# A change to a kernel

A Trainium2 kernel in raw Bass. Each change is traced through the code before it is run; then its result is given, and at the end why.

## The inputs

From the reference program:

~~~python
D_MODEL = 1024
BATCH = 1
SEQ = 256
DEPTH = 1
MOBA_HEADS = 8
MOBA_HEAD_DIM = 64
MOBA_BLOCK = 256
MOBA_TOPK = 3
MOBA_Q_CHUNK = 64
RG_WIDTH = D_MODEL
RG_BLOCKS = 16
RG_BLOCK_DIM = RG_WIDTH // RG_BLOCKS
RG_CONV = 4
RG_C = 8.0
RG_A_MIN = 0.9
RG_A_MAX = 0.999
DIFF_HEADS = 4
DIFF_HEAD_DIM = 64
DIFF_Q_BLOCK = 128
D_FF = 2816
FFN_CONV = 3
N_BRANCHES = 3
RMS_EPS = 1e-6
MOBA_WIDTH = MOBA_HEADS * MOBA_HEAD_DIM
DIFF_QK_WIDTH = DIFF_HEADS * 2 * DIFF_HEAD_DIM
DIFF_V_WIDTH = DIFF_HEADS * 2 * DIFF_HEAD_DIM
IN_WIDTHS = (MOBA_WIDTH, MOBA_WIDTH, MOBA_WIDTH, DIFF_QK_WIDTH, DIFF_QK_WIDTH, DIFF_V_WIDTH, RG_WIDTH, RG_WIDTH, N_BRANCHES * D_MODEL)
IN_COLS = sum(IN_WIDTHS)
_first_inputs = first_inputs
_narrow_inputs = first_inputs
DEPTH_2 = 2
POOL_WINDOWS = (2, 4, 8, 16)
N_POOL_GROUPS = 4
POOL_GROUP_DIM = D_MODEL // 16
POOL_WIDTH = N_POOL_GROUPS * POOL_GROUP_DIM
HEAD_DIM = 64
N_Q_HEADS = D_MODEL // 128
N_KV_HEADS = 2
GROUP = N_Q_HEADS // N_KV_HEADS
def setup_inputs(seed=0):
    out = dict(first_inputs(seed))
    for name, value in second_inputs(seed + 1).items():
        if name != "x":
            out[name + "_2"] = value
    return out
def setup_inputs(seed=0):
    import zlib
    import numpy as np
    out = dict(_drawn_inputs(seed))
    spreads = {}
    factors = {'pool_scale_2': 3.643, 'attn_sinks_2': 8.0}
    for name, (base, spread) in spreads.items():
        noise = np.random.default_rng([zlib.crc32(name.encode()), seed]).standard_normal(out[name].shape)
        drawn = base * np.exp(spread * noise) if base else spread * noise
        out[name] = jnp.asarray(drawn.astype(out[name].dtype))
    for name, factor in factors.items():
        out[name] = (out[name] * factor).astype(out[name].dtype)
    return out
~~~

## The kernel

This version passes the check below. Parts that the changes do not touch are left out, as marked.

~~~python
import math
from contextlib import ExitStack
import numpy as np
import concourse.bass as bass
from concourse import mybir
P = 128
S = 256
DM = 1024
KT = DM // P
HD = 64
FF = 2816
FT = FF // P
# ... lines 13 to 25 left out
def unit_table():
    units, start = [], {}
    def phase(name, array, tiles, parts):
        start[name] = len(units)
        for t in range(tiles):
            at = 0
            for n in parts:
                units.append((array, t, at, n))
# ... lines 34 to 45 left out
    return units, start
UNITS, START = unit_table()
# ... lines 48 to 65 left out
def constants():
# ... lines 67 to 74 left out
    for g, w in enumerate((2, 4, 8, 16)):
# ... lines 76 to 86 left out
def schedule():
# ... lines 88 to 90 left out
    b = START["win1"]
# ... lines 92 to 116 left out
    for l in range(LAYERS2):
        b = START[f"win2{l}"]
# ... lines 119 to 131 left out
    b = START["win1"]
    for i, name in enumerate(("prepare_scalars", "prepare_turns", "prepare_angles", "prepare_sines", "prepare_series",
# ... lines 134 to 140 left out
def build(nc, args, out):
# ... lines 142 to 144 left out
    with ctx:
# ... lines 146 to 169 left out
        tmp = sb("tmp", [P, 4, S])
        acc = sb("acc", [P, 2, S])
        stats = sb("stats", [P, 10])
        small = sb("small", [P, 96])
        with ExitStack() as one:
            u1 = sb("u1", [P, 72, S], stack=one)
        with ExitStack() as two:
            u2 = sb("u2", [P, 44, S], stack=two)
        fhi = sb("fhi", [P, FT, S], r32)
        flo = sb("flo", [P, FT, S], r32)
        dev = sb("dev", [P, KT, S])
# ... lines 181 to 206 left out
        square_sums, dev_sums, shift_sum = ps_misc[:, 0:2], ps_score[:, 0:2], ps_stat[:, 0:S]
# ... lines 208 to 221 left out
        squared, dve_squared, summed, rooted, inverted, spread = (
            sem(n) for n in ("squared", "dve_squared", "summed", "rooted", "inverted", "spread"))
        normed, x_hi, x_lo = sem("normed"), sem("x_hi"), sem("x_lo")
        res_new = sem("res_new")
        shift_ready, centred, dev_squared, scaled = (sem(n) for n in ("shift_ready", "centred", "dev_squared", "scaled"))
        added_q, added_d = sem("added_q"), sem("added_d")
# ... lines 228 to 234 left out
        branch_read, merged, m_hi, m_lo = sem("branch_read"), sem("merged"), sem("m_hi"), sem("m_lo")
# ... lines 236 to 243 left out
        def wait(eng, s, base, it=0, per=0):
            if isinstance(it, int):
                if base + it * per > 0:
                    eng.wait_ge(s, base + it * per)
            else:
                eng.wait_ge(s, it * per + base)
        def repeat(eng, name, count, per, body, peel_first=False):
            rounds = count // per
            lo, hi = (1 if peel_first else 0), rounds - 1
            n0 = START[name]
# ... lines 254 to 279 left out
        def tile(ten, t, it=0, per=0):
            return ten[:, t:t + 1, :] if isinstance(it, int) else ten[:, bass.ds(it * per + t, 1), :]
        def tap(cols, width, k, i, it):
            a = COLS[cols] + width * i + k
            return vec[:, a:a + 1] if isinstance(it, int) else vec[:, bass.ds(it * (6 * width) + a, 1)]
        def as_tile(ap):
            return ap.rearrange("p (o s) -> p o s", o=1)
# ... lines 287 to 301 left out
        results("wout1", KT, res_new)
        results("up1", UPT, conv_done)
        results("down1", KT, res_new)
        for l in range(LAYERS2):
            results(f"win2{l}", WIN2, copied)
            results(f"merge2{l}", MERGE2, branch_read)
            results(f"wout2{l}", KT, res_new)
            results(f"up2{l}", UPT, conv_done)
            results(f"down2{l}", KT, res_new)
        def bank_of(r):
            return unit_bank[r % 3]
        def down_bank(name, t):
            return unit_bank[(RESULT[name] + t % 2) % 3]
        def copies_before(l):
            return 7 * KT + WIN2 * l
        BRANCH_BASE = {0: 0, KT: MERGE1, 2 * KT: MERGE1 + MERGE2}
        def branch_bank(r, which, t):
            return unit_bank[r % 3][:, which * S:(which + 1) * S] if which < 2 else (ps_stat, ps_misc)[t % 2][:, S:2 * S]
        def branch_part(base, t, branch):
            if branch == 0:
                return merged_tile(base, t)
            return tmp[:, 2 * (t % 2) + branch - 1, :]
        def merged_tile(base, t):
            return u1[:, XR + t, :] if base == 0 else u2[:, 42 + t % 2, :]
        def gate_tile(l, branch, t):
            return u1[:, GATE1 + branch * KT + t, :] if l is None else u2[:, GATE2 + branch * KT + t, :]
        NORMS = ("mix", "ffn", "final", "ln10", "ln20", "ln11", "ln21")
        XIN = {n: KT * i for i, n in enumerate(NORMS)}
# ... lines 330 to 344 stand in the diff
                sp.dma_start(x[:, 2 * i:2 * i + 2, :], args["x"][:, 2 * i:2 * i + 2, :]).then_inc(load_x[i], 16)
            sp.dma_start(ident, args["const"][:, 0:P]).then_inc(load_ident, 16)
            sp.dma_start(vec[:], args["vec"]).then_inc(load_vec, 16)
            def load(n, it=0, per=0):
                array, t, first, blocks = UNITS[n]
                wait(sp, split_lo, n - RING + 1, it, per)
                tiles = per // len(DOWN_PARTS) if array.startswith("w_down") else per
                src = args[array][t:t + 1] if isinstance(it, int) else args[array][bass.ds(it * tiles + t, 1)]
                sp.dma_start(raw[:, n % RING, 0:blocks * P], src[:, :, first * P:(first + blocks) * P].rearrange(
                    "o p n -> (o p) n")).then_inc(arrived[n % RING], 16)
            def loads(name, count, per):
                repeat(sp, name, count, per, lambda n, i, it: load(n, it, per))
            for n in range(RING):
                load(n)
            sp.dma_start(const[:, P:], args["const"][:, P:]).then_inc(load_const, 16)
            sp.dma_start(ipos[:], args["positions"]).then_inc(load_pos, 16)
            sp.dma_start(rgw[:], args["rg_w"]).then_inc(load_rg, 16)
            sp.dma_start(poolw[:], args["pool_w"]).then_inc(load_rg, 16)
            for n in range(RING, WIN1 + MERGE1):
                load(n)
            loads("wout1", KT, 3)
            loads("up1", UPT, 6)
            loads("down1", DOWN, 6)
            for l in range(LAYERS2):
                for n in range(START[f"win2{l}"], START[f"merge2{l}"]):
                    load(n)
# ... lines 371 to 379 left out
        def _(pool):
# ... lines 381 to 387 left out
            def step_scores(j):
# ... lines 389 to 391 left out
                wait(pool, logits, j - 1)
                pool.tensor_scalar(table[:, j % 2, :], cst("alibi", 3 * P), 2.0 ** -slope, None, ALU.mult).then_inc(tabled, 1)
            def step_pool_sums(l):
                link(pool.memset(pads[:, :, :, 0:16], 0.0))
                pool.wait_ge(copied, copies_before(l) + 8)
                for i in range(3):
                    w = 2 ** i
                    link(pool.tensor_tensor(pads[:, i + 1, :, 2 * w - 1:16 + S], pads[:, i, :, 2 * w - 1:16 + S],
                                            pads[:, i, :, w - 1:16 + S - w], ALU.add))
                s16 = u2[64:128, 41, :]
                link(pool.tensor_tensor(s16, pads[64:128, 3, 1, 16:16 + S], pads[64:128, 3, 1, 8:8 + S], ALU.add))
                for g, (src, t) in enumerate(((pads[0:64, 1, 0, 16:16 + S], 0), (pads[64:128, 2, 0, 16:16 + S], 0),
# ... lines 404 to 407 left out
                    link(pool.tensor_tensor(dst, src, rc, ALU.mult))
                pool.tensor_tensor(u2[:, 39:41, :], u2[:, 39:41, :], pads[:, 0, :, 16:16 + S], ALU.subtract).then_inc(pooled, 1)
            def step_rg_input(t):
# ... lines 411 to 416 left out
                pool.tensor_scalar(u1[:, QA + t, :], u1[:, KC + t, :], 2.0, -1.0, ALU.mult, ALU.add).then_inc(rg_driven, 1)
# ... lines 418 to 425 left out
                        STEPS[name](*a)
            def ffn(f, name):
                def low(t, it=0):
                    wait(pool, f_hi, FT * f + t + 1, it, 3)
                    pool.tensor_tensor(tile(flo, t, it, 3), tile(fprod, t % 3), tile(fhi, t, it, 3).bitcast(f32), ALU.subtract) \
                        .then_inc(f_lo, 1)
                def body(n, i, it):
                    if i % 2 == 0:
                        return
                    p, t = FT * f + i // 2, i // 2
                    wait(pool, conv_done, KT + 2 * p + 2, it, 6)
                    wait(pool, gelued, p + 1, it, 3)
                    wait(pool, f_lo, p - 2, it, 3)
                    pool.tensor_tensor(tile(fprod, t % 3), tile(ugate, t % 3), tile(uval, t % 3), ALU.mult).then_inc(product, 1)
                    if t or not isinstance(it, int):
                        low(t - 1, it)
                repeat(pool, name, UPT, 6, body, peel_first=True)
                low(FT - 1)
            def merge(base, units):
                for t in range(KT):
                    m = merged_tile(base, t)
                    for branch in (2, 1):
                        done = units * t + (1 if units == 2 and branch == 2 else units)
                        pool.wait_ge(branch_read, BRANCH_BASE[base] + done)
                        ins = pool.tensor_tensor(m, m, branch_part(base, t, branch), ALU.add)
                        if branch == 1:
# ... lines 452 to 474 stand in the diff
                        pool.wait_ge(dev_squared, KT * (i + 1))
                    pool.tensor_tensor(dev[:, t, :], dev[:, t, :], mean_rows, ALU.add).then_inc(recentred, 1)
            for n in range(WIN1):
                steps(n)
            merge(0, 2)
            add_squares("ffn")
            ffn(0, "up1")
            add_squares("final")
            for l in range(LAYERS2):
                for n in range(START[f"win2{l}"], START[f"merge2{l}"]):
                    steps(n)
                merge(KT * (1 + l), 1)
                layer_norm(f"ln1{l}")
                ffn(1 + l, f"up2{l}")
                layer_norm(f"ln2{l}")
        @block.scalar
        def _(act):
            def hi_part(n, it=0, per=0):
                if n >= len(UNITS):
                    return
                blocks = UNITS[n][3]
                wait(act, arrived[n % RING], 16 * (n // RING + 1), it, 16 * per // RING)
                wait(act, unit_done, n - RING + 1, it, per)
                act.activation(whi[:, n % RING, 0:blocks * P], raw[:, n % RING, 0:blocks * P], ACT.Copy).then_inc(split_hi, 1)
            def norm_root(which, eps):
                if which in LNI:
                    act.wait_ge(mean_spread, LNI[which] + 1)
                    act.activation(mean_rows, spread_mean, ACT.Copy).then_inc(mean_copied, 1)
                    act.wait_ge(var_ready, LNI[which] + 1)
                    src, scale = statistic(VAR), 1.0
                else:
                    act.wait_ge(summed, SUM[which])
                    src, scale = square_sums, 1.0 / DM
                act.activation(statistic(DEVIATION), src, ACT.Sqrt, scale=scale, bias=eps_col(eps)).then_inc(rooted, 1)
# ... lines 509 to 515 left out
            def norm_affine(which, last):
                g, b = which[:3] + "_g" + which[3], which[:3] + "_b" + which[3]
                for t in range(KT):
                    act.wait_ge(scaled, KT * LNI[which] + t + 1)
                    if not last:
                        act.activation(xhi[:, t, :], dev[:, t, :], ACT.Identity, scale=col(g, t), bias=col(b, t)).then_inc(x_hi, 1)
                    act.activation(x[:, t, :], dev[:, t, :], ACT.Identity, scale=col(g, t), bias=col(b, t)).then_inc(normed, 1)
            def norm_hi(which, src):
                for t in range(KT):
                    act.wait_ge(normed, XIN[which] + t + 1)
                    act.activation(xhi[:, t, :], src[:, t, :], ACT.Copy).then_inc(x_hi, 1)
            for t in range(0, KT, 2):
                act.wait_ge(load_x[t // 2], 16)
                act.activation(dev[:, t, :], x[:, t, :], ACT.Square).then_inc(squared, 1)
# ... lines 530 to 532 left out
            norm_hi("mix", dev)
            hi_part(1)
            hi_part(2)
            def step_prepare_sines():
                act.wait_ge(angles, 1)
                act.activation(rope_cs[:, 1, :], tmp[:, 0, :], ACT.Sin).then_inc(sines, 1)
                act.activation(rope_cs[:, 0, :], tmp[:, 0, :], ACT.Sin, scale=0.5).then_inc(sines, 1)
# ... lines 540 to 550 left out
            def step_scores(j):
                act.wait_ge(logits, j + 1)
                s = j % 4
                for q, (a, b) in enumerate(((0, P), (P, 3 * P))):
# ... lines 555 to 561 left out
            def step_weights(w):
                act.wait_ge(turned, w + 1)
                wait(act, valued, w - 1)
                act.activation(probT[:, w % 2, :], ps_turn[:, 0:3 * P], ACT.Copy).then_inc(turn_read, 1)
            def step_values(w):
# ... lines 567 to 571 left out
                elif w < 12:
                    h = w - 8
                    act.activation(u1[:, KC + h, :], ps_out[:, 0:S], ACT.Square).then_inc(diff_sq, 1)
# ... lines 575 to 589 left out
            def step_rg_gates(t):
                u = MISC[("rg_gates", t)]
                act.wait_ge(misc_done, u + 1)
                wait(act, rg_in, t - 1)
                act.activation(tmp[:, t % 2, :], ps_misc[:, 0:S], ACT.Tanh, scale=0.5, bias=small[:, HBA + t:HBA + t + 1]).then_inc(rg_tanh, 1)
                act.activation(tmp[:, 2 + t % 2, :], ps_misc[:, S:2 * S], ACT.Tanh, scale=0.5, bias=small[:, HBX + t:HBX + t + 1]).then_inc(misc_read, 1)
                act.wait_ge(rg_tanh, 2 * t + 1)
                act.activation(u1[:, QA + t, :], tmp[:, t % 2, :], ACT.Tanh, scale=small[:, SP2 + t:SP2 + t + 1],
# ... lines 598 to 623 left out
            def steps(n, last):
# ... lines 625 to 627 left out
                    STEPS[name](*a)
                if n < last:
                    hi_part(n + 3)
                for name, *a in late:
                    if name in STEPS:
                        STEPS[name](*a)
            for n in range(WIN1):
                act.wait_ge(unit_done, n + 1)
                ps = bank_of(n)[:, 0:S]
                if 24 <= n < 32:
                    t = n - 24
                    act.activation(u1[:, XR + t, :], ps, ACT.Identity, scale=col("rg_conv", 5 * t + 3),
                                   bias=col("rg_conv", 5 * t + 4)).then_inc(conv_start, 1)
                elif n < 40:
                    act.activation(u1[:, n if n < 24 else RGATE + n - 32, :], ps, ACT.Copy).then_inc(copied, 1)
                else:
                    act.activation(u1[:, GATE1 + n - 40, :], ps, ACT.Tanh, scale=0.5,
                                   bias=small[:, HBG + n - 40:HBG + n - 39]).then_inc(copied, 1)
                steps(n, WIN1 - 1)
            def merge(first, per_tile, base):
                for t in range(KT + 1):
                    if t < KT:
                        for u in range(per_tile):
                            hi_part(first + per_tile * t + u + 2)
                    t -= 1
                    if t < 0:
                        continue
# ... lines 655 to 690 stand in the diff
                    act.activation(tile(fhi, t, it, 3), tile(fprod, t % 3), ACT.Copy).then_inc(f_hi, 1)
                def body(n, i, it):
                    hi_part(n + 2, it, 6)
                    p, r = FT * f + i // 2, (i // 2) % 3
                    wait(act, unit_done, n + 1, it, 6)
                    wait(act, product, p - 2, it, 3)
                    ps, dst = bank_of(RESULT[name] + i)[:, 0:S], (ugate, uval)[i % 2][:, r, :]
                    if silu:
                        act.activation(dst, ps, ACT.Copy, scale=tap(cols, 3, 2, i, it)).then_inc(conv_start, 1)
                    else:
                        act.activation(dst, ps, ACT.Identity, scale=tap(cols, 4, 2, i, it), bias=tap(cols, 4, 3, i, it)) \
                            .then_inc(conv_start, 1)
                    if i % 2:
                        wait(act, conv_done, KT + 2 * p + 1, it, 6)
                        act.activation(ugate[:, r, :], ugate[:, r, :], ACT.Silu if silu else ACT.Gelu_apprx_tanh).then_inc(gelued, 1)
                    elif i or not isinstance(it, int):
                        high(i // 2 - 1, it)
                repeat(act, name, UPT, 6, body, peel_first=True)
                high(FT - 1)
            wout(START["wout1"], "ffn")
            norm_root("ffn", RMS_EPS)
            norm_hi("ffn", dev)
            ffn(0, "up1", "ffn_1", False)
            down("down1", "final")
            norm_root("final", RMS_EPS)
            norm_hi("final", x)
            for l in range(LAYERS2):
                first = START[f"win2{l}"]
# ... lines 719 to 732 left out
                merge(START[f"merge2{l}"], 1, KT * (1 + l))
                wout(START[f"wout2{l}"], f"ln1{l}")
# ... lines 735 to 737 left out
                down(f"down2{l}", f"ln2{l}")
                norm_root(f"ln2{l}", LN_EPS)
                norm_affine(f"ln2{l}", l == LAYERS2 - 1)
        @block.tensor
        def _(pe):
            def product_of(ps, slot, block, hi, lo, first, last):
                w = slice(block * P, (block + 1) * P)
                pe.matmul(ps, whi[:, slot, w], hi, start=first, stop=False)
                pe.matmul(ps, whi[:, slot, w], lo, start=False, stop=False)
                return pe.matmul(ps, wlo[:, slot, w], hi, start=False, stop=last)
            def begin(n, result, it=0, per=0, rper=0):
                wait(pe, split_lo, n + 1, it, per)
                if result is not None and result >= 2:
                    ahead = 0 if isinstance(it, int) else rper
                    done, count = FREE[result - 2 + ahead]
                    wait(pe, done, count - ahead, it, rper)
            def plain(n, result, ps, it=0, per=0, rper=0, ready=None):
                begin(n, result, it, per, rper)
                for k in range(KT):
                    if ready is not None:
                        pe.wait_ge(ready[0], ready[1] + k + 1)
                    mm = product_of(ps, n % RING, k, xhi[:, k, :], xlo[:, k, :], k == 0, k == KT - 1)
                mm.then_inc(unit_done, 1)
            def token_sums(dst, sources):
                for h in range(2):
                    for i, (src, ready, count) in enumerate(sources):
                        if h == 0:
                            pe.wait_ge(ready, count)
                        mm = pe.matmul(dst[:, h:h + 1], src[:, h * P:(h + 1) * P], ones[:, 0:1], start=(i == 0),
                                       stop=(i == len(sources) - 1))
                return mm
            def spread_out(dst, i):
                return pe.matmul(dst, ones[:], diag[:, i, :], start=True, stop=True)
            def rms(which):
# ... lines 772 to 778 stand in the diff
            def layer_norm_shift(which):
                pe.wait_ge(res_new, RES[which] + 1)
# ... lines 781 to 789 stand in the diff
                pe.wait_ge(inverted, SUM[which])
                spread_out(spread_inverse, 1).then_inc(spread, 1)
            def step_turn_v(which, half):
                u = MISC[("turn_v", which, half)]
                pe.wait_ge(copied, 12 * (which + 1))
                wait(pe, misc_read, u)
                for t in range(4):
                    mm = pe.transpose(ps_misc[:, t * P:(t + 1) * P], u1[:, (VA, VC)[which] + t, half * P:(half + 1) * P], ident)
                mm.then_inc(misc_done, 1)
            def step_turn_v2(l):
                u = MISC[("turn_v2", l)]
                pe.wait_ge(copied, copies_before(l) + 2)
                wait(pe, misc_read, u)
                for half in range(NQT):
                    mm = pe.transpose(ps_misc[:, half * P:(half + 1) * P], u2[:, V2, half * P:(half + 1) * P], ident)
                mm.then_inc(misc_done, 1)
            def step_rope(l, i):
                u = MISC[("rope", l, i)]
                tile = K2 if i == 0 else Q2 + i - 1
                pe.wait_ge(copied, copies_before(l) + tile + 1)
                wait(pe, misc_read, u)
                pe.matmul(ps_misc[:, 0:S], swap, u2[:, tile, :], start=True, stop=True).then_inc(misc_done, 1)
            def step_scores(j):
                u, q, k, qp, kp, slope = head(j)
                if j < 16:
                    pe.wait_ge(copied, 12 if j < 8 else 24)
# ... lines 816 to 818 left out
                wait(pe, logits, j)
# ... lines 820 to 822 left out
            def step_weights(w):
                pe.wait_ge(weighted, w + 1)
                wait(pe, turn_read, w)
# ... lines 826 to 829 left out
            def step_values(w):
# ... lines 831 to 834 left out
                elif w < 12:
# ... lines 836 to 842 left out
                wait(pe, out_read, outs_before(w))
                pe.matmul(ps_out[off:off + m, 0:S], v[:, 0, c:c + m], probT[:, w % 2, 0:S], start=True, stop=False)
                pe.matmul(ps_out[off:off + m, P:S], v[:, 1, c:c + m], probT[:, w % 2, S:3 * P], start=False, stop=True).then_inc(valued, 1)
            def step_diff_stats():
                u = MISC[("diff_stats",)]
                wait(pe, misc_read, u)
# ... lines 849 to 856 left out
            def step_rg_gates(t):
# ... lines 858 to 861 left out
                wait(pe, misc_read, u)
# ... lines 863 to 866 left out
            def step_pool_mix(l):
                u = MISC[("pool_mix", l)]
                pe.wait_ge(pooled, l + 1)
                wait(pe, misc_read, u)
# ... lines 871 to 881 left out
            def merge(first, result, units, ready):
                n, r = first, result
                for t in range(KT):
                    for parts in units:
# ... lines 886 to 890 left out
                        for which, (y, blocks) in enumerate(parts):
# ... lines 892 to 897 left out
            def wout(name, base, which):
                for t in range(KT):
                    r = RESULT[name] + t
                    plain(START[name] + t, r, bank_of(r)[:, 0:S], ready=(m_lo, base) if t == 0 else None)
                    if t == 1 and which in LNI:
                        layer_norm_shift(which)
            def up(name, which):
                def body(n, i, it):
                    r = RESULT[name] + i
                    plain(n, r, bank_of(r)[:, 0:S], it, 6, 6, ready=(x_lo, XPART[which]) if i == 0 and isinstance(it, int) else None)
                repeat(pe, name, UPT, 6, body, peel_first=True)
            def down(name, f, which):
                def body(n, i, it):
# ... lines 911 to 913 left out
                    if t == 0 and isinstance(it, int):
                        pe.wait_ge(f_lo, FT * f + k0 + DOWN_PARTS[part])
                    for k in range(DOWN_PARTS[part]):
                        mm = product_of(down_bank(name, t)[:, 0:S], n % RING, k, fhi[:, k0 + k, :], flo[:, k0 + k, :],
                                        k0 + k == 0, k0 + k == FT - 1)
                    mm.then_inc(unit_done, 1)
                    if which in LNI and i == len(DOWN_PARTS) and isinstance(it, int) and it == 0:
# ... lines 921 to 929 left out
            merge(START["merge1"], RESULT["merge1"], [[(0, 4), (12, 4)], [(4, 8)]],
# ... lines 931 to 936 left out
            for l in range(LAYERS2):
                name = f"win2{l}"
                for i in range(WIN2):
                    r = RESULT[name] + i
                    plain(START[name] + i, r, bank_of(r)[:, 0:S], ready=(x_lo, XPART["ln20" if l else "final"]) if i == 0 else None)
                    steps(START[name] + i)
                merge(START[f"merge2{l}"], RESULT[f"merge2{l}"], [[(0, 2), (2, 4), (6, 2)]],
# ... lines 944 to 947 left out
                down(f"down2{l}", 1 + l, f"ln2{l}")
                layer_norm(f"ln2{l}")
        @block.vector
        def _(dve):
# ... lines 952 to 956 left out
            def lo_part(n, it=0, per=0):
# ... lines 958 to 960 left out
                wait(dve, split_hi, n + 1, it, per)
                dve.tensor_tensor(wlo[:, n % RING, w], raw[:, n % RING, w], whi[:, n % RING, w].bitcast(f32), ALU.subtract) \
                    .then_inc(split_lo, 1)
            def low(dst, src, hi, done):
                dve.tensor_tensor(dst, src, hi.bitcast(f32), ALU.subtract).then_inc(done, 1)
            def on_diagonal(i, c, done):
                for h in range(2):
                    ins = dve.tensor_scalar(diag[:, i, h * P:(h + 1) * P], ident, statistic(c + h, 1), None, ALU.mult)
                ins.then_inc(done, 1)
# ... lines 970 to 983 left out
            def deviation(which, t, it=0):
                wait(dve, shift_ready, LNI[which] + 1)
                wait(dve, res_new, RES[which] + t + 1, it, 2)
                dve.scalar_tensor_tensor(tile(dev, t, it, 2), as_tile(shift_sum), -1.0 / P, tile(x, t, it, 2), ALU.mult, ALU.add) \
                    .then_inc(centred, 1)
            def layer_norm(which, last):
                i = LNI[which]
                dve.wait_ge(dev_summed, i + 1)
                link(dve.tensor_scalar(statistic(NMEAN), dev_sums, -1.0 / DM, None, ALU.mult))
# ... lines 993 to 996 left out
                dve.scalar_tensor_tensor(statistic(VAR), square_sums, 1.0 / DM, statistic(MEAN2), ALU.mult, ALU.subtract).then_inc(var_ready, 1)
                dve.wait_ge(mean_copied, i + 1)
                link(dve.tensor_tensor(dev[:, 0, :], dev[:, 0, :], mean_rows, ALU.add))
                invert(which)
                for s in range(KT + 2):
                    if s < KT:
                        if s:
                            dve.wait_ge(recentred, (KT - 1) * i + s)
                        dve.tensor_tensor(dev[:, s, :], dev[:, s, :], spread_inverse, ALU.mult).then_inc(scaled, 1)
                    if s >= 2 and not last:
# ... lines 1007 to 1012 left out
            for t in range(1, KT, 2):
                dve.wait_ge(load_x[t // 2], 16)
                dve.tensor_tensor(dev[:, t, :], x[:, t, :], x[:, t, :], ALU.mult).then_inc(dve_squared, 1)
# ... lines 1016 to 1018 left out
            rms("mix", "norm_mix_g", dev)
# ... lines 1020 to 1022 left out
            def step_prepare_scalars():
# ... lines 1024 to 1026 left out
                for i in range(2):
                    link(dve.tensor_tensor_reduce(out=lamdot[:], in0=col(f"lq{i + 1}", 0, HD), in1=col(f"lk{i + 1}", 0, HD), scale=1.0,
                                                  scalar=0.0, op0=ALU.mult, op1=ALU.add, accum_out=small[:, LAMS + i:LAMS + i + 1]))
                link(dve.tensor_scalar(neg, col("rg_lambda", 0, KT), -1.0, None, ALU.mult))
                dve.tensor_tensor(small[:, SP2:SP2 + KT], neg, col("rg_lambda", 0, KT), ALU.max).then_inc(prep, 1)
            def step_prepare_turns():
                dve.wait_ge(load_pos, 16)
                dve.wait_ge(load_const, 16)
                link(dve.tensor_copy(tmp[:, 1, :], ipos[:]))
                link(dve.tensor_scalar(tmp[:, 0, :], tmp[:, 1, :], cst("freq", 1), None, ALU.mult))
                link(dve.tensor_scalar(tmp[:, 1, :], tmp[:, 0, :], 1.0 / (2 * math.pi), None, ALU.mult))
                link(dve.tensor_scalar(tmp[:, 1, :], tmp[:, 1, :], ROUND, None, ALU.add))
                link(dve.tensor_scalar(tmp[:, 1, :], tmp[:, 1, :], -ROUND, None, ALU.add))
            def step_prepare_angles():
                for part in TWO_PI:
                    link(dve.scalar_tensor_tensor(tmp[:, 0, :], tmp[:, 1, :], -part, tmp[:, 0, :], ALU.mult, ALU.add))
                dve.tensor_scalar(tmp[:, 0, :], tmp[:, 0, :], PI32, -PI32, ALU.min, ALU.max).then_inc(angles, 1)
            def step_prepare_series():
                dve.wait_ge(lam_exp, 2)
                y = small[:, SP2:SP2 + KT]
                link(dve.tensor_scalar(z, y, 2.0, None, ALU.add))
# ... lines 1048 to 1050 left out
                link(dve.tensor_scalar(poly, z2, 1.0 / 15, 1.0 / 13, ALU.mult, ALU.add))
                terms(11)
            def terms(*ds):
                for d in ds:
                    link(dve.tensor_tensor(poly, poly, z2, ALU.mult))
                    link(dve.tensor_scalar(poly, poly, 1.0 / d, None, ALU.add))
            def step_prepare_sum():
                terms(9, 7, 5, 3)
            def step_prepare_softplus():
# ... lines 1060 to 1062 left out
                link(dve.scalar_tensor_tensor(small[:, SP2:SP2 + KT], poly, 4.0, neg, ALU.mult, ALU.add))
                link(dve.tensor_tensor(small[:, NLAM:NLAM + 1], small[:, LAMS + 3:LAMS + 4], small[:, LAMS + 2:LAMS + 3], ALU.subtract))
                link(dve.tensor_scalar(small[:, NLAM:NLAM + 1], small[:, NLAM:NLAM + 1], -LAM_INIT, None, ALU.add))
            def step_prepare_cosines():
                dve.wait_ge(sines, 2)
                link(dve.tensor_tensor(rope_cs[:, 0, :], rope_cs[:, 0, :], rope_cs[:, 0, :], ALU.mult))
                link(dve.tensor_scalar(rope_cs[:, 0, :], rope_cs[:, 0, :], -2.0, 1.0, ALU.mult, ALU.add))
                dve.memset(small[:, 91:92], 0.0).then_inc(prep, 1)
            def step_scores(j):
# ... lines 1072 to 1082 left out
                for q, (a, b) in enumerate(((0, P), (P, 3 * P))):
                    r = dve.tensor_tensor_reduce(out=prob[:, s, a:b], in0=ps_score[:, a:b], in1=tab[:, a:b], scale=HD ** -0.5,
                                                 scalar=-3.0e38, op0=ALU.add, op1=ALU.max, accum_out=neg_max[:, q:q + 1])
# ... lines 1086 to 1090 left out
            def step_weights(w):
                js = score_heads(w)
                dve.wait_ge(expd, js[-1] + 1)
                for j in js:
                    s = j % 4
                    total = small[:, ROWSUM + 2 * s:ROWSUM + 2 * s + 2]
                    if w >= 12:
                        link(dve.tensor_tensor(total, total, small[:, SINK + 2 * s:SINK + 2 * s + 2], ALU.add))
# ... lines 1099 to 1105 left out
                for q, a, b in ranges:
                    r = dve.tensor_scalar(prob[:, s, a:b], prob[:, s, a:b], small[:, RECIP + 2 * s + q:RECIP + 2 * s + q + 1], None, ALU.mult)
                    if len(js) == 2:
                        link(r)
                        r = dve.scalar_tensor_tensor(prob[:, s, a:b], prob[:, s1, a:b], r1[:, q:q + 1], prob[:, s, a:b], ALU.mult, ALU.add)
# ... lines 1111 to 1129 left out
            def step_rg_gates(t):
                dve.wait_ge(misc_read, MISC[("rg_gates", t)] + 1)
                xr = u1[:, XR + t, :]
                dve.scalar_tensor_tensor(xr, tmp[:, 2 + t % 2, :], 1.0, xr, ALU.add, ALU.mult).then_inc(rg_in, 1)
            def step_rg_recip(t):
                dve.wait_ge(rg_tanh, 2 * t + 2)
                rec = u1[:, KC + t, :]
                link(dve.tensor_scalar(rec, u1[:, QA + t, :], 1.0, None, ALU.add))
                dve.reciprocal(rec, rec).then_inc(rg_recip, 1)
            def step_rg_scan(t):
                dve.wait_ge(rg_driven, t + 1)
                dve.tensor_tensor_scan(u1[:, VA + t, :], u1[:, QA + t, :], u1[:, XR + t, :], 0.0, ALU.mult, ALU.add).then_inc(rg_state, 1)
# ... lines 1142 to 1144 left out
            def step_rope(l, i):
                dve.wait_ge(misc_done, MISC[("rope", l, i)] + 1)
                t = u2[:, K2 if i == 0 else Q2 + i - 1, :]
                wait(dve, roped, 5 * l + i)
                dve.tensor_tensor(tmp[:, 3, :], ps_misc[:, 0:S], rope_cs[:, 1, :], ALU.mult).then_inc(misc_read, 1)
                link(dve.tensor_tensor(t, t, rope_cs[:, 0, :], ALU.mult))
                dve.wait_ge(misc_read, MISC[("rope", l, i)] + 1)
                dve.tensor_tensor(t, t, tmp[:, 3, :], ALU.add).then_inc(roped, 1)
# ... lines 1153 to 1155 left out
            def step_gated_conv(l, t):
# ... lines 1157 to 1161 left out
                link(dve.tensor_scalar(y, z[:, 2:], col(f"conv{l}", 3 * t + 2), None, ALU.mult))
                for k in (1, 0):
                    link(dve.scalar_tensor_tensor(y, z[:, k:k + S], col(f"conv{l}", 3 * t + k), y, ALU.mult, ALU.add))
                dve.tensor_tensor(y, y, u2[:, GB + t, :], ALU.mult).then_inc(gconv, 1)
                dve.wait_ge(gconv_hi, 2 * l + t + 1)
                low(ylo[:, 6 + t, :], y, yhi[:, 6 + t, :], gconv_lo)
            STEPS = {"prepare_scalars": step_prepare_scalars, "prepare_turns": step_prepare_turns,
                     "prepare_angles": step_prepare_angles, "prepare_series": step_prepare_series,
                     "prepare_sum": step_prepare_sum, "prepare_softplus": step_prepare_softplus,
                     "prepare_cosines": step_prepare_cosines, "scores": step_scores, "weights": step_weights, "values": step_values,
                     "diff_stats": step_diff_stats, "diff_norm": step_diff_norm, "rg_gates": step_rg_gates, "rg_recip": step_rg_recip, "rg_scan": step_rg_scan,
                     "rg_split": step_rg_split, "rope": step_rope, "pool_mix": step_pool_mix, "gated_conv": step_gated_conv}
            def steps(n, last):
                for name, *a in SLOTS.get(n + 1, []):
                    if name == "weights":
                        STEPS[name](*a)
                if n < last:
                    lo_part(n + 3)
                for name, *a in SLOTS.get(n, []):
                    if name in STEPS and name != "weights":
                        STEPS[name](*a)
            def merge(l, first, result, units, base):
                def split(t):
                    dve.wait_ge(m_hi, base + t + 1)
                    dve.scalar_tensor_tensor(xlo[:, t, :], merged_tile(base, t), 0.5, xhi[:, t, :].bitcast(f32), ALU.mult,
                                             ALU.subtract).then_inc(m_lo, 1)
                n, r = first, result
# ... lines 1189 to 1196 stand in the diff
                        for which, branch in enumerate(branches):
                            ins = dve.scalar_tensor_tensor(branch_part(base, t, branch), gate_tile(l, branch, t), 1.0,
# ... lines 1199 to 1204 stand in the diff
                dve.scalar_tensor_tensor(tile(x, t, it, tiles), tile(x, t, it, tiles), alpha, as_tile(bank[:, 0:S]), ALU.mult, ALU.add) \
                    .then_inc(res_new, 1)
# ... lines 1207 to 1216 stand in the diff
                    q = KT + UPT * f + i
                    dst = (ugate, uval)[i % 2][:, (i // 2) % 3, :]
                    ps = bank_of(RESULT[name] + i)
                    wait(dve, conv_start, q + 1, it, 6)
                    dve.scalar_tensor_tensor(dst[:, 1:], ps[:, 0:S - 1], tap(cols, width, 1, i, it), dst[:, 1:], ALU.mult, ALU.add) \
                        .then_inc(tap1, 1)
                    wait(dve, tap1, q - KT + 1, it, 6)
                    dve.scalar_tensor_tensor(dst[:, 2:], ps[:, 0:S - 2], tap(cols, width, 0, i, it), dst[:, 2:], ALU.mult, ALU.add) \
                        .then_inc(conv_done, 1)
                repeat(dve, name, UPT, 6, body, peel_first=True)
# ... lines 1227 to 1238 stand in the diff
                    ps, xr = bank_of(n), u1[:, XR + t, :]
                    dve.wait_ge(conv_start, t + 1)
                    for back in (1, 2):
                        link(dve.scalar_tensor_tensor(xr[:, back:], ps[:, 0:S - back], col("rg_conv", 5 * t + 3 - back), xr[:, back:],
                                                      ALU.mult, ALU.add))
                    dve.scalar_tensor_tensor(xr[:, 3:], ps[:, 0:S - 3], col("rg_conv", 5 * t), xr[:, 3:], ALU.mult, ALU.add) \
                        .then_inc(conv_done, 1)
                steps(n, WIN1 - 1)
            merge(None, START["merge1"], RESULT["merge1"], [(0, 2), (1,)], 0)
            wout("wout1", "ffn", 1.0)
            rms("ffn", "norm_ffn_g", dev)
            up(0, "up1", "ffn_1", 4)
            down("down1", "final", 1.0)
            rms("final", "final_g", x)
            for l in range(LAYERS2):
                lo_part(START[f"win2{l}"] + 2)
                for n in range(START[f"win2{l}"], START[f"merge2{l}"]):
                    steps(n, START[f"merge2{l}"] - 1)
                merge(l, START[f"merge2{l}"], RESULT[f"merge2{l}"], [(0, 1, 2)], KT * (1 + l))
                wout(f"wout2{l}", f"ln1{l}", ALPHA)
                layer_norm(f"ln1{l}", False)
                up(1 + l, f"up2{l}", f"ffn_2{l}", 3)
                down(f"down2{l}", f"ln2{l}", ALPHA)
                layer_norm(f"ln2{l}", l == LAYERS2 - 1)
ROUND = 1.5 * 2.0 ** 23
def _two_pi_parts():
# ... lines 1265 to 1291 left out
def layout(g):
# ... lines 1293 to 1317 left out
    for l in range(LAYERS2):
        w_in = g["w_in_2"][l]
        u, q, k, v, xc, gb, gc, gates = np.split(w_in, np.cumsum([256, 512, 128, 128, 256, 256, 256]), 1)
# ... lines 1321 to 1336 left out
def kernel(**inputs):
# ... lines 1338 to 1341 left out
    args = {n: nc.dram_tensor(f"in_{n}", a.shape, mybir.dt.from_np(a.dtype), kind="ExternalInput").ap() for n, a in arrays.items()}
# ... lines 1343 to 1346 left out
~~~

## The check

Each version is built for the chip and then run in the instruction-level simulator with its race detector on. The run must end, and the outputs must be finite and agree with the reference within bounds. A version can fail by a data race, a semaphore race, a deadlock, NaN or inf, wrong values, a read of memory that it has not written, or a refusal by the build. The simulator fills memory that was never written with NaN and refuses most reads of bytes that still belong to an earlier tile.

## Change 1, to the kernel above

~~~diff
--- before.py
+++ after.py
@@ -330,15 +330,11 @@
         XPART = XIN
         SUM = {n: i + 1 for i, n in enumerate(NORMS)}
         SQ = {"mix": 0, "ffn": KT // 2, "final": KT // 2 + KT}
-        ACCQ = {n: (KT - 1) * i for i, n in enumerate(NORMS[1:])}
+        ACCQ = {n: (KT - 2) * i for i, n in enumerate(NORMS[1:])}
         LNI = {"ln10": 0, "ln20": 1, "ln11": 2, "ln21": 3}
         RES = {"ffn": 0, "final": KT, "ln10": 2 * KT, "ln20": 3 * KT, "ln11": 4 * KT, "ln21": 5 * KT}
-        def deviations_due(t):
-            return [] if t < 2 else [0, 1, 2] if t == 2 else [t]
-        def deviations_due_down(t, it):
-            if not isinstance(it, int):
-                return [t - 2]
-            return [] if t < 2 else [4, 5, 6] if t == KT - 2 else [7]
+        def square_place(t, it):
+            return as_tile(tmp[:, t % (4 if isinstance(it, int) else 2), :])
         @block.sync
         def _(sp):
             for i in range(KT // 2):
@@ -452,23 +448,24 @@
                             ins.then_inc(merged, 1)
                         else:
                             link(ins)
-            def add_tile(which, t, sums, src, done, base):
-                if t == 0:
-                    pool.tensor_copy(acc[:, sums, :], src).then_inc(done, 1)
-                else:
-                    pool.wait_ge(done, base + t)
-                    pool.tensor_tensor(acc[:, sums, :], acc[:, sums, :], src, ALU.add).then_inc(done, 1)
+            def add_tile(t, sums, one, other, done, base):
+                if t == 1:
+                    pool.tensor_tensor(acc[:, sums, :], other, one, ALU.add).then_inc(done, 1)
+                elif t > 1:
+                    pool.wait_ge(done, base + t - 1)
+                    pool.tensor_tensor(acc[:, sums, :], acc[:, sums, :], one, ALU.add).then_inc(done, 1)
             def add_squares(which):
                 for t in range(KT - 1):
                     pool.wait_ge(squared, SQ[which] + t + 1)
-                    add_tile(which, t, 0, dev[:, t, :], added_q, ACCQ[which])
+                    add_tile(t, 0, dev[:, t, :], dev[:, 0, :], added_q, ACCQ[which])
             def layer_norm(which):
                 i = LNI[which]
                 for t in range(KT - 1):
                     pool.wait_ge(centred, KT * i + t + 1)
-                    add_tile(which, t, 1, dev[:, t, :], added_d, (KT - 1) * i)
+                    add_tile(t, 1, dev[:, t, :], dev[:, 0, :], added_d, (KT - 2) * i)
                     pool.wait_ge(dev_squared, KT * i + t + 1)
-                    add_tile(which, t, 0, tmp[:, t % 2, :], added_q, ACCQ[which])
+                    ring = 2 if which[:3] == "ln2" and t < 4 else 4
+                    add_tile(t, 0, tmp[:, t % ring, :], tmp[:, 0, :], added_q, ACCQ[which])
                 pool.wait_ge(mean_copied, i + 1)
                 for t in range(1, KT):
                     if t == KT - 1:
@@ -655,36 +652,38 @@
                     act.wait_ge(merged, base + t + 1)
                     act.activation(xhi[:, t, :], merged_tile(base, t), ACT.Copy, scale=0.5).then_inc(m_hi, 1)
             merge(START["merge1"], 2, 0)
-            def square_deviation(which, t, it=0):
+            def square(which, t, it=0):
+                if which not in LNI:
+                    wait(act, res_new, RES[which] + t + 1, it, 2)
+                    act.activation(tile(dev, t, it, 2), tile(x, t, it, 2), ACT.Square).then_inc(squared, 1)
+                    return
                 wait(act, centred, KT * LNI[which] + t + 1, it, 2)
-                if t >= 2 or not isinstance(it, int):
+                if not isinstance(it, int):
                     wait(act, added_q, ACCQ[which] + t - 1, it, 2)
-                act.activation(as_tile(tmp[:, t % 2, :]), tile(dev, t, it, 2), ACT.Square).then_inc(dev_squared, 1)
+                elif t >= 4:
+                    act.wait_ge(added_q, ACCQ[which] + t - 2)
+                act.activation(square_place(t, it), tile(dev, t, it, 2), ACT.Square).then_inc(dev_squared, 1)
             def wout(first, which):
                 for t in range(KT):
                     hi_part(first + t + 2)
                     if t == 0:
                         load_sqrt()
                     if which in LNI:
-                        for u in deviations_due(t):
-                            square_deviation(which, u)
+                        due = [] if t < 3 else [0, 1] if t == 3 else [t - 2] if t < KT - 1 else [KT - 3, KT - 2]
                     else:
-                        act.wait_ge(res_new, RES[which] + t + 1)
-                        act.activation(dev[:, t, :], x[:, t, :], ACT.Square).then_inc(squared, 1)
+                        due = [t - 1] if t else []
+                    for u in due:
+                        square(which, u)
+                square(which, KT - 1)
             def down(name, which):
                 def body(n, i, it):
                     hi_part(n + 2, it, 6)
-                    t = i // 3
-                    if i % 3 < 2:
-                        return
-                    if which in LNI:
-                        for u in deviations_due_down(t, it):
-                            square_deviation(which, u, it)
-                    else:
-                        wait(act, res_new, RES[which] + t + 1, it, 2)
-                        act.activation(tile(dev, t, it, 2), tile(x, t, it, 2), ACT.Square).then_inc(squared, 1)
+                    if i % 3 == 1 and not (isinstance(it, int) and i < 6):
+                        square(which, i // 3 - 2, it)
                 load_sqrt()
                 repeat(act, name, DOWN, 6, body, peel_first=True)
+                square(which, KT - 2)
+                square(which, KT - 1)
             def ffn(f, name, cols, silu):
                 def high(t, it=0):
                     wait(act, product, FT * f + t + 1, it, 3)
@@ -772,7 +771,7 @@
                 if which == "mix":
                     sources = [(dev[:, t, :], (squared, dve_squared)[t % 2], t // 2 + 1) for t in range(KT)]
                 else:
-                    sources = [(acc[:, 0, :], added_q, ACCQ[which] + KT - 1), (dev[:, KT - 1, :], squared, SQ[which] + KT)]
+                    sources = [(acc[:, 0, :], added_q, ACCQ[which] + KT - 2), (dev[:, KT - 1, :], squared, SQ[which] + KT)]
                 token_sums(square_sums, sources).then_inc(summed, 1)
                 pe.wait_ge(inverted, SUM[which])
                 spread_out(spread_inverse, 1).then_inc(spread, 1)
@@ -781,9 +780,9 @@
                 pe.matmul(shift_sum, ones[:], x[:, 0, :], start=True, stop=True).then_inc(shift_ready, 1)
             def layer_norm(which):
                 i = LNI[which]
-                token_sums(dev_sums, [(acc[:, 1, :], added_d, (KT - 1) * (i + 1)), (dev[:, KT - 1, :], centred, KT * (i + 1))]) \
+                token_sums(dev_sums, [(acc[:, 1, :], added_d, (KT - 2) * (i + 1)), (dev[:, KT - 1, :], centred, KT * (i + 1))]) \
                     .then_inc(dev_summed, 1)
-                token_sums(square_sums, [(acc[:, 0, :], added_q, ACCQ[which] + KT - 1), (tmp[:, 1, :], dev_squared, KT * (i + 1))]) \
+                token_sums(square_sums, [(acc[:, 0, :], added_q, ACCQ[which] + KT - 2), (tmp[:, 3, :], dev_squared, KT * (i + 1))]) \
                     .then_inc(summed, 1)
                 pe.wait_ge(mean_ready, i + 1)
                 spread_out(spread_mean, 0).then_inc(mean_spread, 1)
@@ -1189,16 +1188,17 @@
                 for t in range(KT):
                     for unit, branches in enumerate(units):
                         lo_part(n + 2)
-                        if unit == len(units) - 1 and t:
-                            split(t - 1)
                         dve.wait_ge(unit_done, n + 1)
                         if t >= 2:
                             dve.wait_ge(merged, base + t - 1)
+                            dve.wait_ge(m_lo, base + t - 1)
                         for which, branch in enumerate(branches):
                             ins = dve.scalar_tensor_tensor(branch_part(base, t, branch), gate_tile(l, branch, t), 1.0,
                                                            branch_bank(r, which, t), ALU.add, ALU.mult)
                         ins.then_inc(branch_read, 1)
                         n, r = n + 1, r + 1
+                    if t:
+                        split(t - 1)
                 split(KT - 1)
             def residual(name, t, n, alpha, bank, it=0, per=0, tiles=0):
                 wait(dve, unit_done, n + 1, it, per)
@@ -1207,10 +1207,12 @@
             def wout(name, which, alpha):
                 for t in range(KT):
                     lo_part(START[name] + t + 2)
+                    if which in LNI and t >= 2:
+                        for u in [0, 1] if t == 2 else [t - 1]:
+                            deviation(which, u)
                     residual(name, t, START[name] + t, alpha, bank_of(RESULT[name] + t))
-                    if which in LNI:
-                        for u in deviations_due(t):
-                            deviation(which, u)
+                if which in LNI:
+                    deviation(which, KT - 1)
             def up(f, name, cols, width):
                 def body(n, i, it):
                     lo_part(n + 2, it, 6)
@@ -1227,12 +1229,16 @@
             def down(name, which, alpha):
                 def body(n, i, it):
                     lo_part(n + 2, it, 6)
+                    t = i // 3
+                    if which in LNI and i % 3 == 0 and not (isinstance(it, int) and t < 2):
+                        deviation(which, t - 2, it)
                     if i % 3 == 2:
-                        residual(name, i // 3, n, alpha, down_bank(name, i // 3), it, 6, 2)
-                        if which in LNI:
-                            for u in deviations_due_down(i // 3, it):
-                                deviation(which, u, it)
+                        if which in LNI and t == KT - 1:
+                            deviation(which, KT - 2)
+                        residual(name, t, n, alpha, down_bank(name, t), it, 6, 2)
                 repeat(dve, name, DOWN, 6, body, peel_first=True)
+                if which in LNI:
+                    deviation(which, KT - 1)
             for n in range(WIN1):
                 if 24 <= n < 32:
                     t = n - 24
~~~

### Trace

1. Hunks in order.
 - Tables: `ACCQ` steps by KT-2 = 6; both `deviations_due` helpers go; `square_place` picks a `tmp` slot, t%4 in unrolled code and t%2 in a loop.
 - Pool: `add_tile` does nothing at t=0 and adds tiles 0 and 1 at t=1; `layer_norm` reads `tmp` by `ring`.
 - Scalar: `square` merges two paths and trails by one or two tiles in `wout` and `down`.
 - Tensor: counts become KT-2, and the last square is read from `tmp[:, 3, :]`.
 - Vector: `split(t - 1)` follows the units of tile t, with a new `m_lo` wait; `deviation` moves ahead of `residual` in `wout` and `down`.

2. Increment totals. `add_squares` runs t=0..6. t=0 increments nothing, t=1 gives base+1, and t=2 waits for `base + t - 1` = base+1 and gives base+2, up to t=6 giving base+6. `ACCQ` = 0, 6, 12, 18, 24, 30, and tensor waits for `ACCQ[which] + KT - 2` = base+6. `added_d` uses 6*i and `(KT - 2) * (i + 1)`. Both chains agree.

3. Inputs of the first sum. `other` is `dev[:, 0, :]` or `tmp[:, 0, :]`. At t=1 Pool has passed `squared` SQ+2, or `centred` 8i+2 and `dev_squared` 8i+2, so both operands exist. The open question is whether tile 0's slot survives until then, taken next.

4. `tmp` slots, ln1 (`wout`, all unrolled). Square t goes to t%4; Pool's ring is 4. Squares 0 to 3 have no wait and fill four slots. Square 4 waits for base+2, and slot 0 was read by the add at base+1. Square 5 waits for base+3 (slot 1, read at base+1), square 6 for base+4 (slot 2, read at base+2), and square 7 for base+5 (slot 3, read at base+3). Add k needs only square k, so none of these waits circles back.
 Slots 2 and 3 are new here. Their earlier users are `branch_part` writes of merge tile 7, read by Pool before `merged`, for which the scalar engine waited before `m_hi`. Those accesses are ordered.

5. `tmp` slots, ln2 (`down`). `DOWN` is 24 units, three per tile, and the old helper's tests t==KT-2 and [7] fix absolute i in the last peeled round. The left-out lines of `repeat` give the loop's base, but the old `[t - 2]` in the loop had to mean tiles 0..3, because the tail did 4..7. The new loop squares are therefore 0..3 in slots 0,1,0,1, and Pool's ring is 2 for t<4. Square 2 waits for base+1, after the add that read both slots 0 and 1. Square 3 waits for base+2. In the tail, square 4 takes slot 0 after base+2, the add that read square 2 there. Square 5 takes slot 1 after base+3, the add that read square 3. Squares 6 and 7 take 2 and 3, and Pool reads 4,5,6 from 0,1,2. Tensor reads slot 3 after `dev_squared` 8(i+1). Slots agree for every tile.

6. Coverage of squares and deviations.
 - Scalar `wout`, ln1: t=3 [0,1], t=4 [2], t=5 [3], t=6 [4], t=7 [5,6], then 7. For ffn: t-1 each trip, then 7.
 - Scalar `down`: loop 0..3, i=19 gives 4, i=22 gives 5, then 6 and 7.
 - Vector `wout`: t=2 [0,1], t=3 [2], t=7 [6], then 7.
 - Vector `down`: loop 0..3, i=18 gives 4, i=21 gives 5, i=23 gives 6 before residual 7, then 7.
 Each produces eight, in ascending order, as the counting waits assume.

7. Could the new Vector order deadlock in `wout`? At t=2 it waits for `shift_ready`, issued by tensor after unit 1 and after `res_new` RES+1. Residuals 0 and 1 are already issued, and `lo_part` of unit 4 precedes the deviations. That lo part needs the scalar `hi_part` at t=2, where `due` is empty. At t=7, squares 5 and 6 need `centred` 7; Vector issues deviation 6 after `lo_part(first + 9)`, whose hi part precedes the squares. No cycle.

8. The same for `down`. Square u sits at i=3u+7. Vector deviates u at i=3u+6 after `lo_part(n + 2)`, unit 3u+8, whose hi part is issued at scalar i=3u+6. The shift is sent after unit 3, before Vector's i=6. Square u's added_q wait concerns earlier squares only. In `down1`, square u waits only for residual u at i=3u+2. Progress holds.

9. Reads and overwrites of `dev`. `deviation` waits for `res_new` RES+t+1, which covers the same-engine read of x that the Trainium skill's VectorE page says a pipeline drain does not protect. Vector's later rewrite of `dev[:, 0, :]` waits for `mean_copied`, which follows tensor's wait for all `added_d`, so Pool's new read of tile 0 is finished. Pool's recentring retains its per-tile `dev_squared` waits.

10. First write of `acc` in a norm, now at t=1. Tensor's reads of the previous sums lead to `summed`, the root, the normalised x, and the products behind the next `res_new`; the `squared` or `centred` wait therefore follows them.

11. Merge. At tile t branch 0 writes `u2[:, 42 + t % 2, :]`, last read by `split(t - 2)`. That split is issued after tile t-1's units, and the new `m_lo` wait base+t-1 is exactly its count, the bases being 0, 8, 16. It also covers the scalar read through `m_hi`. Pool's reads are covered by `merged`. `split(t - 1)` waits for `m_hi` base+t, needing `merged` of t-1 and hi parts up to first+2t+3 in the first merge; these need unit first+2t, whose lo part was issued. After t=7 comes `split(6)`, then `split(7)`: eight splits. No hold-up arises.

12. PSUM and legality. The moved deviations read `ps_stat`, and tensor's shift write is ordered by `shift_ready`; the later spreads follow `mean_ready`, behind every `centred`. Pool's adds have only SBUF operands, as the Trainium skill's PSUM page requires. `square_place` gives [P,1,S], matching `tile(dev, ...)`. No buffer grows.

13. Forecast: the version should pass. The riskiest access is square 4 of ln2 into slot 0 where the ring changes from two to four, closed by `act.wait_ge(added_q, ACCQ[which] + t - 2)`. What remains is the unseen body of `repeat` and any use of the changed counts in left-out lines.

Verdict before the run: it passes the check (chance of passing: 90 in 100).

### Result

The version passed the check.

## Why change 1 passed

A near version failed with a data race:

~~~text
RaceCondition: Single-core race (core 0)
WRITE(u2) without proper synchronization with prior op READ(u2) which is DVE instruction #763, but this WRITE is only synchronized with DVE instructions through #758.
Prior Instruction I-14718 : DVE TensorScalarPtr wait:S[m_hi]>=9 out=[dt.float32r@xlo_set:[[2048, 128], [1, 256]]] in=[dt.float32@u2_set+10752:[[11264, 128], [1, 256]], 0.5, dt.float32@xhi_set:[[2048, 128], [1, 256]]] op0=AluOpType.mult reverse0=False op1=AluOpType.subtract reverse1=False apply_transpose=False is_tensor_scalar_addr=False is_scalar_tensor_tensor=True is_tensor_tensor_scan=False negate_second_output=False  update:S[m_lo]++1
[cut]
~~~

From that version to this one:

~~~diff
--- before.py
+++ after.py
@@ -465,5 +465,5 @@
                     add_tile(t, 1, dev[:, t, :], dev[:, 0, :], added_d, (KT - 2) * i)
                     pool.wait_ge(dev_squared, KT * i + t + 1)
-                    ring = 2 if which[:3] == "ln2" and t < KT - 2 * 2 else 4
+                    ring = 2 if which[:3] == "ln2" and t < 4 else 4
                     add_tile(t, 0, tmp[:, t % ring, :], tmp[:, 0, :], added_q, ACCQ[which])
                 pool.wait_ge(mean_copied, i + 1)
@@ -679,13 +679,9 @@
                 def body(n, i, it):
                     hi_part(n + 2, it, 6)
-                    if isinstance(it, int) and n < START[name] + 6:
-                        return
-                    last = isinstance(it, int)
-                    if i % 3 == 1:
+                    if i % 3 == 1 and not (isinstance(it, int) and i < 6):
                         square(which, i // 3 - 2, it)
-                        if last and i // 3 == KT - 1:
-                            square(which, KT - 2)
                 load_sqrt()
                 repeat(act, name, DOWN, 6, body, peel_first=True)
+                square(which, KT - 2)
                 square(which, KT - 1)
             def ffn(f, name, cols, silu):
@@ -1196,4 +1192,5 @@
                         if t >= 2:
                             dve.wait_ge(merged, base + t - 1)
+                            dve.wait_ge(m_lo, base + t - 1)
                         for which, branch in enumerate(branches):
                             ins = dve.scalar_tensor_tensor(branch_part(base, t, branch), gate_tile(l, branch, t), 1.0,
~~~

The fragile place is the merge, where tile t overwrites `u2[:, 42 + t % 2, :]`, which `split(t - 2)` reads on the same Vector queue. In the kernel above, a second-layer merge ran `split(t - 1)` before tile t's branch products. Its wait for `m_hi` at base+t follows `merged` and `branch_read` of tile t-1, which were issued after `split(t - 2)`, so that split was covered.

The change puts `split(t - 1)` after tile t's products. At tile 2, `merged` at base+1 then reaches back only to tile 0's products. `dve.wait_ge(m_lo, base + t - 1)` now orders the write.

The near version lacks that line. Its message names a split waiting for `S[m_hi]>=9`, reading `u2_set+10752`: 10752 = 42 × 256, base 8, so `split(0)` of the first second-layer merge. The unordered write is likely tile 2's branch 0. The split is #763 and the synchronized edge #758, which fits tile 0's last product, followed by one lo part, three products and the split. The first merge has a separate `u1[:, XR + t, :]` per tile and cannot collide so.

The rule, from the message: a later Vector write needs a wait or an explicit drain that covers the earlier Vector read, even though both are on one engine. The other lines between the versions leave that read and write alone. What the chip does without the wait: not run.

The trace in hindsight. The forecast was right. Step 11 decided it: it found that `split(t - 2)` now follows tile t-1's units and that the `m_lo` wait at base+t-1 is exactly that split's count. The near version's message confirms the pair at t=2, where the count is 9. No step that the verdict rests on is false. Step 9 is loose where it gives Pool's recentring per-tile `dev_squared` waits: that loop has one, at t = KT-1, and the per-tile waits stand in the sums before it. Step 13 ranked the `tmp` slot change as riskiest, while the near run broke at the merge that step 11 closed. The pass settles step 13's open doubt about `repeat` for this simulator. Step 8's shift position rests on the length of `DOWN_PARTS`, step 11's unit count on `RING`, and step 5's loop base on `repeat`; those lines are left out.

To carry over. When a read of a two-slot buffer is moved later on its own engine's queue, check that some wait before the slot's next write still reaches back past that read, because a chain that started from an instruction issued after the read may no longer do so.
